# A change to a kernel

A Trainium2 kernel in Tile. Each change is traced through the code before it is run; then its result is given, and at the end why.

## The inputs

From the reference program:

~~~python
D_MODEL = 1024
BATCH = 1
SEQ = 512
DEPTH = 2
POOL_GROUPS = 4
POOL_WINDOWS = (2, 4, 8, 16)
POOL_WIDTH = 3 * D_MODEL // 8
POOL_GROUP_DIM = POOL_WIDTH // POOL_GROUPS
CONV_WIDTH = 3 * D_MODEL // 8
HEAD_DIM = 64
DIL_CONFIGS = ((128, 1), (512, 4), (2048, 16))
HEADS_PER_GROUP = 4
ATTN_HEADS = HEADS_PER_GROUP * len(DIL_CONFIGS)
ATTN_WIDTH = ATTN_HEADS * HEAD_DIM
ATTN_OUT_WIDTH = HEADS_PER_GROUP * HEAD_DIM
ROT_DIM = HEAD_DIM // 4
ROPE_THETA = 500000.0
QUERY_BLOCK = 128
N_BRANCHES = 3
IN_SPLITS = (POOL_WIDTH, CONV_WIDTH, CONV_WIDTH, CONV_WIDTH, ATTN_WIDTH, ATTN_WIDTH, ATTN_WIDTH, N_BRANCHES * D_MODEL)
IN_WIDTH = POOL_WIDTH + 3 * CONV_WIDTH + 3 * ATTN_WIDTH + N_BRANCHES * D_MODEL
MEM_LEN = 256
MEM_HEADS = 4
MEM_HEAD_DIM = D_MODEL // 8
MEM_WIDTH = MEM_HEADS * MEM_HEAD_DIM
D_FF = ((8 * D_MODEL // 3 + 127) // 128) * 128
CONV_K = 3
RMS_EPS = 1e-6
GRID_W = 64
CTX_LEN = 256
ROPE_THETA_2 = 10000.0
NORM_EPS = 1e-6
NEG_INF = -1e30
C_V = 64
def setup_inputs(seed=0):
    out = dict(first_inputs(seed))
    for name, value in second_inputs(seed + 1).items():
        if name != "x":
            out[name + "_2"] = value
    return out
def setup_inputs(seed=0):
    import zlib
    import numpy as np
    out = dict(_drawn_inputs(seed))
    spreads = {}
    factors = {'ada_b_2': 5.683,
     'norm_g_2': 3.206,
     'ab_sink_2': 64.0,
     'diff_lambda_2': 8.0,
     'diff_subln_g_2': 8.0,
     'mla_q_norm_g_2': 8.0,
     'mla_kv_norm_g_2': 7.593}
    for name, (base, spread) in spreads.items():
        noise = np.random.default_rng([zlib.crc32(name.encode()), seed]).standard_normal(out[name].shape)
        drawn = base * np.exp(spread * noise) if base else spread * noise
        out[name] = jnp.asarray(drawn.astype(out[name].dtype))
    for name, factor in factors.items():
        out[name] = (out[name] * factor).astype(out[name].dtype)
    return out
~~~

## The kernel

This version passes the check below. Parts that the changes do not touch are left out, as marked.

~~~python
import math
from contextlib import ExitStack
import numpy as np
import concourse.bass as bass
import concourse.tile as tile
from concourse import mybir
from concourse.masks import make_identity
from concourse._compat import with_exitstack
F32 = mybir.dt.float32
R = mybir.dt.float32r
BF = mybir.dt.bfloat16
I32 = mybir.dt.int32
AF = mybir.ActivationFunctionType
ALU = mybir.AluOpType
AX = mybir.AxisListType
PSUM = bass.MemoryType.PSUM
P = 128
S = 512
D = 1024
KC = D // P
DEPTH = 2
NF = 22
EPS = 1e-6
NEG = -1e30
NT = S // P
def f32(ap):
    return ap.bitcast(F32)
class Net:
    def __init__(self, tc, ctx, I, out):
        self.tc, self.nc, self.I, self.out = tc, tc.nc, I, out
        nc = self.nc
        e = ctx.enter_context
        self.const = e(tc.tile_pool(name="const", bufs=1))
        self.ps = e(tc.tile_pool(name="psum", bufs=4, space=PSUM))
        self.sm = e(tc.tile_pool(name="small", bufs=6))
        self.ident = self.const.tile([P, P], F32, name="ident")
        make_identity(nc, self.ident)
        self.identb = self.const.tile([P, P], BF, name="identb")
        nc.vector.tensor_copy(self.identb, self.ident)
        self.mhalf = self.const.tile([P, 8], F32, name="mhalf")
        nc.vector.memset(self.mhalf, -0.5)
    def psum(self):
        return self.ps.tile([P, 2, 512], F32, name="ps")
    def copy(self, out, in_, scale=1.0):
        return self.nc.scalar.activation(out, in_, AF.Copy, scale=scale)
    def sub(self, out, a, b):
        return self.nc.vector.tensor_tensor(out, a, b, op=ALU.subtract)
    def split(self, hi, lo, src):
        self.copy(hi, src)
        self.sub(lo, src, f32(hi))
    def wload(self, src):
        n = src.shape[1]
        raw = self.rawp.tile([P, 1024], F32, name="raw")
        hi = self.wp.tile([P, 1024], R, name="whi")
        lo = self.wp.tile([P, 1024], R, name="wlo")
        self.nc.sync.dma_start(raw[:, :n], src)
        self.split(hi[:, :n], lo[:, :n], raw[:, :n])
        return hi, lo
    def mm3(self, ps, l, r, first, last):
        mm = self.nc.tensor.matmul
        mm(ps, lhsT=l[0], rhs=r[0], start=first, stop=False)
        mm(ps, lhsT=l[0], rhs=r[1], start=False, stop=False)
        mm(ps, lhsT=l[1], rhs=r[0], start=False, stop=last)
    def gain(self, row):
        g = self.gp.tile([P, D], F32, name="g")
        self.nc.sync.dma_start(g, row.partition_broadcast(P))
        return g
    def rstd(self, ms, n=1):
        r = self.sm.tile([P, 8], F32, name="rstd")
        self.nc.gpsimd.tensor_scalar(r[:, :n], ms, 1.0, EPS, op0=ALU.mult, op1=ALU.add)
        self.nc.gpsimd.tensor_tensor(r[:, :n], r[:, :n], self.mhalf[:, :n], op=ALU.pow)
        return r[:, :n]
    def meansq(self, src, n=D):
        ms = self.sm.tile([P, 1], F32, name="ms")
        junk = self.t2.tile([P, D], BF, name="t2")
        self.nc.scalar.activation(junk[:, :n], src, AF.Square, scale=n ** -0.5, accum_out=ms)
        return ms
    def to_T(self, src, hT, t):
        ps = self.psum()
        for kc in range(KC):
            self.nc.tensor.transpose(ps[:, kc // 4, (kc % 4) * P : (kc % 4 + 1) * P], src[:, kc * P : (kc + 1) * P], self.ident)
        for h in range(2):
            v = ps[:, h].rearrange("p (k t) -> p k t", k=4)
            sl = (slice(None), slice(4 * h, 4 * h + 4), slice(t * P, (t + 1) * P))
            self.split(hT[0][sl], hT[1][sl], v)
    def prenorm(self, x, g, hT, t, shift=None):
        r = self.rstd(self.meansq(x))
        h = self.big.tile([P, D], F32, name="big")
        self.nc.vector.scalar_tensor_tensor(h, x, r, g, op0=ALU.mult, op1=ALU.mult)
        if shift is not None:
            self.nc.vector.tensor_tensor(h, h, shift, op=ALU.add)
        self.to_T(h, hT, t)
    def postnorm(self, x, y, g):
        r = self.rstd(self.meansq(y))
        yg = self.big.tile([P, D], F32, name="big")
        self.nc.vector.tensor_tensor(yg, y, g, op=ALU.mult)
        self.nc.vector.scalar_tensor_tensor(x, yg, r, x, op0=ALU.mult, op1=ALU.add)
    def new_hT(self, n=S):
        return (self.hp.tile([P, KC, n], R, name="hThi"), self.hp.tile([P, KC, n], R, name="hTlo"))
    def projT(self, ps, unit, hT, kcs, col=0, n=S, w=P, off=0, first=True, last=True):
        for i, kc in enumerate(kcs):
            c = off + i * col
            self.mm3(ps, (unit[0][:, c : c + w], unit[1][:, c : c + w]), (hT[0][:, kc, :n], hT[1][:, kc, :n]),
                     first and i == 0, last and i == len(kcs) - 1)
    def out_part(self, acts, wsrc, ntile, yps, first, last, epi):
        nc = self.nc
        units = [self.wload(w) for w in wsrc]
        for t in range(ntile):
# ... lines 109 to 117 left out
            elif first:
                yps[t] = self.u4.tile([P, D], F32, name="u4")
# ... lines 120 to 124 left out
    def setup1(self):
        nc, I = self.nc, self.I
        c = self.const
        self.x = []
        xv = I["x"].rearrange("(j b) d -> b j d", b=4)
        for b in range(4):
            t = c.tile([P, D], F32, name=f"x{b}")
            nc.sync.dma_start(t, xv[b])
            self.x.append(t)
    def rope1(self):
        nc, I = self.nc, self.I
        c = self.c1
        self.cos2 = c.tile([P, 4, 16], F32, name="cos2")
        self.sin2 = c.tile([P, 4, 16], F32, name="sin2")
        with self.tc.tile_pool(name="ropetmp", bufs=1) as tp:
            pi = tp.tile([P, 4], I32, name="pi")
            nc.sync.dma_start(pi, I["positions"].rearrange("o (p b) -> (o p) b", b=4))
            pf = tp.tile([P, 4], F32, name="pf")
            nc.vector.tensor_copy(pf, pi)
            inv = tp.tile([P, 8], F32, name="inv")
            nc.sync.dma_start(inv, I["inv_freq"].partition_broadcast(P))
            r = tp.tile([P, 4, 8], F32, name="r")
# ... lines 147 to 153 left out
            n = tp.tile([P, 4, 8], F32, name="n")
# ... lines 155 to 162 left out
            a = tp.tile([P, 4, 8], F32, name="a")
# ... lines 164 to 169 left out
    def consts1(self):
        nc, I, c = self.nc, self.I, self.c1
        self.mask0 = c.tile([P, 7 * P], BF, name="mask0")
        self.mask12 = c.tile([P, 2 * P], BF, name="mask12")
        with self.tc.tile_pool(name="masktmp", bufs=1) as tp:
            m = tp.tile([P, 9 * P], F32, name="m")
            nc.sync.dma_start(m, I["mask1"])
            nc.vector.tensor_copy(self.mask0, m[:, : 7 * P])
            nc.vector.tensor_copy(self.mask12, m[:, 7 * P :])
        self.poolc = c.tile([P, 3, 2, 17], F32, name="poolc")
        nc.sync.dma_start(self.poolc, I["poolc"])
    def tok_proj(self, hT, wsrc, ntile, n, evac, nk=KC):
        half = (ntile + 1) // 2
        pss = [self.psum() for _ in range(half)]
        for u in range((nk + 1) // 2):
            w = self.wload(wsrc[u])
            for k in range(min(2, nk - 2 * u)):
                kc = 2 * u + k
                for t in range(ntile):
                    self.mm3(pss[t // 2][:, t % 2, :n], (hT[0][:, kc, t * P : (t + 1) * P], hT[1][:, kc, t * P : (t + 1) * P]),
                             (w[0][:, k * n : k * n + n], w[1][:, k * n : k * n + n]), kc == 0, kc == nk - 1)
        for i, ps in enumerate(pss):
            evac(i, ps)
    def attn1(self, l, p, hT, oT):
        nc, I = self.nc, self.I
        W = I["w_qkv"]
        work = self.work
        sc = 64 ** -0.5
        vt = work.tile([P, 4, 384], F32, name="vt")
        toks = []
        for w in range(2):
            tok = work.tile([P, 4, 384], F32, name="tok")
            self.tok_proj(hT, W[l, p, w], 4, 384, lambda i, ps, tok=tok: self.copy(tok[:, 2 * i : 2 * i + 2], ps[:, :, :384]))
            U = tok.rearrange("p b (h d) -> p b h d", d=64)
            A = work.tile([P, 4, 6, 16], F32, name="ropeA")
            B = work.tile([P, 4, 6, 16], F32, name="ropeB")
# ... lines 206 to 212 left out
            toks.append(tok)
        self.tok_proj(hT, W[l, p, 2], 4, 384, lambda i, ps: self.copy(vt[:, 2 * i : 2 * i + 2], ps[:, :, :384]))
        T0, T12 = [], []
        for tok in toks:
            ps = self.psum()
            for b in range(4):
                nc.tensor.transpose(ps[:, 0, b * P : (b + 1) * P], tok[:, b, 0:P], self.ident)
            t0 = self.qk.tile([P, 2, 512], R, name="qk")
            self.split(t0[:, 0], t0[:, 1], ps[:, 0])
            T0.append(t0)
            ps = self.psum()
            for g in range(2):
                for b in range(4):
                    nc.tensor.transpose(ps[:, g, b * P : (b + 1) * P], tok[:, b, (g + 1) * P : (g + 2) * P], self.ident)
            t12 = self.qk.tile([P, 2, 512], F32, name="qk")
            nc.vector.tensor_copy(t12, ps)
            T12.append(t12)
        q0, k0 = T0
        q12, k12 = T12
        pso = self.psum()
        for half in range(2):
            PTs = [work.tile([P, 6, 256], F32, name="PT", bufs=2) for _ in range(2)]
            for b in (2 * half, 2 * half + 1):
                for hl in range(2):
                    rows = slice(64 * hl, 64 * hl + 64)
                    qs = slice(b * P, (b + 1) * P)
                    ps = self.psum()
                    self.mm3(ps[:, 0], (q0[rows, 0, qs], q0[rows, 1, qs]), (k0[rows, 0], k0[rows, 1]), True, False)
                    nc.tensor.matmul(ps[:, 0], lhsT=self.identb, rhs=self.mask0[:, (3 - b) * P : (7 - b) * P], start=False, stop=True)
                    for g in range(2):
# ... lines 243 to 247 left out
                    pt = self.psum()
                    for k in range(6):
                        nc.tensor.transpose(pt[:, k // 4, (k % 4) * P : (k % 4 + 1) * P], Pt[:, k * P : (k + 1) * P], self.ident)
                    dst = PTs[hl][:, :, (b % 2) * P : (b % 2 + 1) * P]
                    src = pt.rearrange("p a b -> p (a b)")[:, :768].rearrange("p (k q) -> p k q", k=6)
                    if hl:
                        self.copy(dst, src)
                    else:
                        nc.vector.tensor_copy(dst, src)
            mm = nc.tensor.matmul
# ... lines 258 to 268 left out
    def softmax(self, sv, n, scale, sink=None):
        nc = self.nc
        m = self.sm.tile([P, 1], F32, name="m")
        nc.vector.reduce_max(m, sv, axis=AX.X)
        nm = self.sm.tile([P, 1], F32, name="nm")
        nc.vector.tensor_scalar(nm, m, -scale, None, op0=ALU.mult)
        Pt = self.work.tile([P, 768], F32, name="P", bufs=2)
        den = self.sm.tile([P, 1], F32, name="den")
        nc.scalar.activation(Pt[:, :n], sv, AF.Exp, bias=nm, scale=scale, accum_out=den)
        nc.vector.reciprocal(den, den)
        nc.gpsimd.tensor_scalar(Pt[:, :n], Pt[:, :n], den, 1.0, op0=ALU.mult, op1=ALU.mult)
        return Pt
    def shifts(self, dst, src, k):
        if k in (1, 2):
            return [(dst[:, k:4, :], src[:, 0 : 4 - k, :]), (dst[:, 0:k, 1:], src[:, 4 - k : 4, : P - 1])]
        j = k // 4
        return [(dst[:, :, j:], src[:, :, : P - j])]
    def conv3(self, c, u, w):
        nc = self.nc
        nc.scalar.activation(c, u, AF.Identity, scale=w[:, 2:3])
        for k in (1, 2):
            for d, s in self.shifts(c, u, k):
                nc.vector.scalar_tensor_tensor(d, s, w[:, 2 - k : 3 - k], d, op0=ALU.mult, op1=ALU.add)
    def mix1(self, l):
        tc, nc, I = self.tc, self.nc, self.I
        with ExitStack() as ctx:
            e = ctx.enter_context
            self.wp = e(tc.tile_pool(name="w", bufs=4))
            self.gp = e(tc.tile_pool(name="g", bufs=2))
            self.u4 = e(tc.tile_pool(name="u4", bufs=8))
            self.t2 = e(tc.tile_pool(name="t2", bufs=7))
            work = e(tc.tile_pool(name="cw", bufs=1))
            g = self.gain(I["norm_mix_pre"][l])
            hT = self.new_hT()
            with tc.tile_pool(name="big", bufs=2) as self.big:
# ... lines 304 to 306 left out
            with tc.tile_pool(name="attn", bufs=1) as self.work, tc.tile_pool(name="qk", bufs=4) as self.qk:
                for p in range(2):
                    oT.append(self.u4.tile([P, 2, 512], R, name="u4"))
                    self.attn1(l, p, hT, oT[p])
            cw = work.tile([P, 3, 3], F32, name="cw")
            nc.sync.dma_start(cw, I["conv_b_w"][l])
            pscale = work.tile([P, 3], F32, name="pscale")
            nc.sync.dma_start(pscale, I["pool_scale"][l])
            bT = []
            for c in range(3):
# ... lines 317 to 319 left out
                bx = self.t2.tile([P, 4, P], F32, name="t2")
                self.copy(bx, ua[:, 0].rearrange("p (b j) -> p b j", b=4))
                u = self.t2.tile([P, 4, P], F32, name="t2")
                nc.vector.tensor_tensor(u, bx, ua[:, 1].rearrange("p (b j) -> p b j", b=4), op=ALU.mult)
                cv = self.t2.tile([P, 4, P], F32, name="t2")
# ... lines 325 to 329 left out
                t = self.u4.tile([P, 2, 512], R, name="u4")
# ... lines 331 to 333 left out
            for c in range(3):
                ps = self.psum()
                self.projT(ps[:, 0], self.wload(I["w_pool"][l, c]), hT, range(KC), col=P)
                u = self.t2.tile([P, 4, P], F32, name="t2")
                self.copy(u, ps[:, 0].rearrange("p (b j) -> p b j", b=4))
                cur, keep = u, []
                for i, k in enumerate((1, 2, 4, 8)[: c + 2]):
                    nxt = self.t2.tile([P, 4, P], F32, name="t2")
# ... lines 342 to 346 left out
                t = self.t2.tile([P, 4, P], F32, name="t2")
# ... lines 348 to 352 left out
                tt = self.u4.tile([P, 2, 512], R, name="u4")
# ... lines 354 to 359 left out
            for c in range(3):
# ... lines 361 to 364 left out
                t = self.u4.tile([P, 2, 512], R, name="u4")
                self.scaled_split(t, ps[:, 0], pscale[:, c : c + 1])
                aT.append(t)
            mp = e(tc.tile_pool(name="mT", bufs=KC))
            self.big = e(tc.tile_pool(name="big", bufs=2))
            mT = []
            for d in range(KC):
# ... lines 372 to 375 left out
                for br in range(3):
                    ps = self.psum()
                    self.projT(ps[:, 0], self.wload(I["w_gate"][l, br * KC + d]), hT, range(KC), col=P)
                    th = self.t2.tile([P, 512], F32, name="t2")
# ... lines 380 to 384 left out
                    n = self.t2.tile([P, 512], F32, name="t2")
# ... lines 386 to 389 left out
                t = mp.tile([P, 2, 512], R, name="mT")
# ... lines 391 to 400 left out
    def mem1(self, l):
        tc, nc, I = self.tc, self.nc, self.I
        with ExitStack() as ctx:
            e = ctx.enter_context
            self.wp = e(tc.tile_pool(name="w", bufs=5))
            self.gp = e(tc.tile_pool(name="g", bufs=2))
            self.u4 = e(tc.tile_pool(name="u4", bufs=8))
            self.t2 = e(tc.tile_pool(name="t2", bufs=2))
            self.big = e(tc.tile_pool(name="big", bufs=2))
            mp = e(tc.tile_pool(name="mem", bufs=1))
            g = self.gain(I["norm_memkv"][l])
            mT = (mp.tile([P, KC, 256], R, name="mThi"), mp.tile([P, KC, 256], R, name="mTlo"))
            for t in range(2):
                m = self.big.tile([P, D], F32, name="big")
                nc.sync.dma_start(m, I["mem"][t * P : (t + 1) * P])
                self.prenorm(m, g, mT, t)
            kT = mp.tile([P, 4, 2, 256], R, name="kT")
# ... lines 418 to 422 left out
            V = (mp.tile([P, 2, 512], R, name="Vhi"), mp.tile([P, 2, 512], R, name="Vlo"))
# ... lines 424 to 429 left out
            qT = [self.u4.tile([P, 2, 512], R, name="u4") for _ in range(4)]
            oT = [self.u4.tile([P, 2, 512], R, name="u4") for _ in range(4)]
            for half in range(2):
                cs = slice(half * 256, half * 256 + 256)
                PT = (mp.tile([P, 8, 256], R, name="PThi"), mp.tile([P, 8, 256], R, name="PTlo"))
# ... lines 435 to 439 left out
                for t in (2 * half, 2 * half + 1):
# ... lines 441 to 445 left out
                    Pt = self.big.tile([P, 4, 256], F32, name="big")
# ... lines 447 to 463 left out
    def softmax4(self, Pt, sv, scale, nsink=None, group=4):
        nc = self.nc
        m = self.sm.tile([P, 4], F32, name="m4")[:, :group]
        nc.vector.reduce_max(m, sv, axis=AX.X)
        nm = self.sm.tile([P, 4], F32, name="nm4")[:, :group]
        nc.vector.tensor_scalar(nm, m, -scale, None, op0=ALU.mult)
        if nsink is not None:
            nc.vector.tensor_tensor(nm, nm, nsink, op=ALU.min)
        den = self.sm.tile([P, 4], F32, name="den4")[:, :group]
        for h in range(group):
            nc.scalar.activation(Pt[:, h], sv[:, h], AF.Exp, bias=nm[:, h : h + 1], scale=scale, accum_out=den[:, h : h + 1])
        if nsink is not None:
            es = self.sm.tile([P, 4], F32, name="es4")[:, :group]
            nc.vector.tensor_tensor(es, nm, nsink, op=ALU.subtract)
            nc.scalar.activation(es, es, AF.Exp)
            nc.vector.tensor_tensor(den, den, es, op=ALU.add)
        nc.vector.reciprocal(den, den)
        for h in range(group):
            nc.gpsimd.tensor_scalar(Pt[:, h], Pt[:, h], den[:, h : h + 1], 1.0, op0=ALU.mult, op1=ALU.mult)
    def ffn1(self, l):
        tc, nc, I = self.tc, self.nc, self.I
        last_layer = l == DEPTH - 1
        with ExitStack() as ctx:
            e = ctx.enter_context
            self.wp = e(tc.tile_pool(name="w", bufs=6))
            self.gp = e(tc.tile_pool(name="g", bufs=2))
            self.u4 = e(tc.tile_pool(name="u4", bufs=10))
            self.t2 = e(tc.tile_pool(name="t2", bufs=6))
            self.big = e(tc.tile_pool(name="big", bufs=2))
            cp = e(tc.tile_pool(name="cw", bufs=1))
            cw = cp.tile([P, NF, 3], F32, name="cw")
# ... lines 495 to 507 left out
            for n in (5, 5, 5, 4, 3):
                acts = []
                for f in range(f0, f0 + n):
# ... lines 511 to 513 left out
                    c = self.t2.tile([P, 4, P], F32, name="t2")
# ... lines 515 to 517 left out
                    a = self.t2.tile([P, 512], F32, name="t2")
                    nc.vector.tensor_tensor(a, cf, ps[:, 1], op=ALU.mult)
                    t = self.u4.tile([P, 2, 512], R, name="u4")
# ... lines 521 to 531 left out
    def reorder(self):
        nc = self.nc
        d = self.dram.tile([S, D], F32, name="xd")
        for b in range(4):
            nc.sync.dma_start(d[b * P : (b + 1) * P], self.x[b])
        for t in range(4):
            for b in range(4):
                nc.sync.dma_start(self.x[t][32 * b : 32 * b + 32], d[b * P + 32 * t : b * P + 32 * t + 32])
    def scaled_split(self, t, ps, s):
        full = self.t2.tile([P, 512], F32, name="t2")
        self.nc.scalar.activation(full, ps, AF.Identity, scale=s)
        self.split(t[:, 0], t[:, 1], full)
    def ada_setup(self):
        nc, I = self.nc, self.I
        raw = self.const.tile([P, 2, KC], F32, name="craw")
        nc.sync.dma_start(raw[:, 0], I["c_2"].rearrange("o (k p) -> p (o k)", p=P))
        nc.sync.dma_start(raw[:, 1], I["c_ctx_2"].rearrange("(k p) -> p k", p=P))
        self.cT = self.const.tile([P, KC, 32], F32, name="cT")
        nc.gpsimd.memset(self.cT, 0.0)
        nc.scalar.activation(self.cT[:, :, 0:2].rearrange("p k r -> p r k"), raw, AF.Silu)
        self.ada = [self.dram.tile([2, 6 * D], F32, name=f"ada{l}") for l in range(DEPTH)]
    def ada_rows(self, l, pool):
        nc, I = self.nc, self.I
        W = I["ada_w_2"][l]
        bias = pool.tile([P, 3, 512], F32, name="adab")
# ... lines 557 to 561 left out
        for s in range(3):
            ps = self.psum()[:, 0]
            for kc in range(KC):
                for u in range(2):
                    raw = pool.tile([P, 1024], F32, name="adaw", bufs=3)
# ... lines 567 to 574 left out
    def ada_row(self, l, row, i):
        t = self.gp.tile([P, D], F32, name="g")
        self.nc.sync.dma_start(t, self.ada[l][row, i * D : (i + 1) * D].partition_broadcast(P))
        return t
    def mod_gain(self, l, gi, row, i):
        g = self.gain(self.I["norm_g_2"][l, gi])
        sc = self.ada_row(l, row, i + 1)
        self.nc.vector.scalar_tensor_tensor(g, sc, 1.0, g, op0=ALU.add, op1=ALU.mult)
        return g, self.ada_row(l, row, i)
    def gate_gain(self, l, gi, row, i):
        g = self.gain(self.I["norm_g_2"][l, gi])
        ga = self.ada_row(l, row, i)
        self.nc.vector.tensor_tensor(g, g, ga, op=ALU.mult)
        return g
    def setup2(self):
        nc, I = self.nc, self.I
        c = self.xcp
        self.xc = []
        for t in range(2):
            x = self.xcp.tile([P, D], F32, name=f"xc{t}")
# ... lines 595 to 597 left out
        for n, w in (("cos_ab", 64), ("sin_ab", 64), ("cos_c", 32), ("sin_c", 32)):
            t = c.tile([P, 4, w], F32, name=n)
            nc.sync.dma_start(t, I[n])
            self.tabs[n] = t
        self.mask2 = c.tile([P, 2 * P], BF, name="mask2")
        with self.tc.tile_pool(name="masktmp", bufs=1) as tp:
            m = tp.tile([P, 2 * P], F32, name="m")
            nc.sync.dma_start(m, I["mask2"])
            nc.vector.tensor_copy(self.mask2, m)
            lv = tp.tile([P, 2, 2, 64], F32, name="lv")
            nc.sync.dma_start(lv, I["diff_lambda_2"].rearrange("e r d -> (e r d)").partition_broadcast(P))
            pr = tp.tile([P, 2, 64], F32, name="pr")
            nc.vector.tensor_tensor(pr, lv[:, :, 0], lv[:, :, 1], op=ALU.mult)
            e2 = tp.tile([P, 2], F32, name="e2")
            nc.vector.reduce_sum(e2, pr, axis=AX.X)
            nc.scalar.activation(e2, e2, AF.Exp)
            self.nlam = c.tile([P, 1], F32, name="nlam")
# ... lines 615 to 617 left out
        self.sink = c.tile([P, 8], F32, name="sink")
        nc.sync.dma_start(self.sink, I["ab_sink_2"].rearrange("e h -> (e h)").partition_broadcast(P))
        self.nsink = c.tile([P, 8], F32, name="nsink")
        nc.vector.tensor_scalar(self.nsink, self.sink, -1.0, None, op0=ALU.mult)
        self.subln = c.tile([P, P], F32, name="subln")
        nc.sync.dma_start(self.subln, I["diff_subln_g_2"].rearrange("e d -> (e d)").partition_broadcast(P))
        nc.vector.tensor_scalar(self.subln, self.subln, 1.0 - lam_init, None, op0=ALU.mult)
    def rope2(self, U, cos, sin, nh, dim):
        nc = self.nc
        q = dim // 4
        A = self.work.tile([P, 4, 64], F32, name="ropeA", bufs=1)[:, :nh, :dim]
        B = self.work.tile([P, 4, 64], F32, name="ropeB", bufs=1)[:, :nh, :dim]
# ... lines 630 to 637 left out
    def transposed(self, tok, col, ntile, pool, name, w=P):
        ps = self.psum().rearrange("p a b -> p (a b)")
        for t in range(ntile):
            self.nc.tensor.transpose(ps[:w, t * P : (t + 1) * P], tok[:, t, col : col + w], self.ident)
        r = pool.tile([P, 2, ntile * P], R, name=name)
        self.split(r[:w, 0], r[:w, 1], ps[:w, : ntile * P])
        return r
    def ab_proj(self, hT, i):
        tok = self.work.tile([P, 6, 256], F32, name="tok")
        v = self.work.tile([P, 6, P], F32, name="v", bufs=2)
        def evac(i, ps):
            self.copy(tok[:, 2 * i : 2 * i + 2], ps[:, :, 0:256])
            self.nc.vector.tensor_copy(v[:, 2 * i : 2 * i + 2], ps[:, :, 256:384])
        self.tok_proj(hT, self.I["ab_w_in_2"][i], 6, 384, evac)
        for t in range(4):
            self.rope2(tok[:, t].rearrange("p (h d) -> p h d", d=64), self.tabs["cos_ab"][:, t], self.tabs["sin_ab"][:, t], 4, 64)
        return tok, v
    def probs(self, sv, n, scale, sink=None):
        nc = self.nc
        m = self.sm.tile([P, 1], F32, name="m")
        nc.vector.reduce_max(m, sv, axis=AX.X)
        nm = self.sm.tile([P, 1], F32, name="nm")
        nc.vector.tensor_scalar(nm, m, -scale, None, op0=ALU.mult)
        if sink is not None:
            nc.vector.tensor_tensor(nm, nm, self.nsink[:, sink : sink + 1], op=ALU.min)
        Pt = self.work.tile([P, 1024], F32, name="P", bufs=3)[:, :n]
        den = self.sm.tile([P, 1], F32, name="den")
        nc.scalar.activation(Pt, sv, AF.Exp, bias=nm, scale=scale, accum_out=den)
        if sink is not None:
            es = self.sm.tile([P, 1], F32, name="es")
            nc.scalar.activation(es, self.sink[:, sink : sink + 1], AF.Exp, bias=nm)
            nc.vector.tensor_tensor(den, den, es, op=ALU.add)
        nc.vector.reciprocal(den, den)
        return Pt, den
    def norm_probs(self, Pt, r):
        self.nc.gpsimd.tensor_scalar(Pt, Pt, r, 1.0, op0=ALU.mult, op1=ALU.mult)
    def transposed_probs(self, Pt, nk, dst, eng):
        pt = self.psum().rearrange("p a b -> p (a b)")
        for k in range(nk):
            self.nc.tensor.transpose(pt[:, k * P : (k + 1) * P], Pt[:, k * P : (k + 1) * P], self.ident)
        src = pt[:, : nk * P].rearrange("p (k q) -> p k q", k=nk)
        if eng:
            self.copy(dst, src)
        else:
            self.nc.vector.tensor_copy(dst, src)
    def diff_head(self, h, hT, oB):
        nc, work = self.nc, self.work
        tok, v = self.ab_proj(hT, h)
# ... lines 686 to 688 left out
        for t in range(6):
            q = slice(t * P, (t + 1) * P)
            nk = 6 if t < 4 else 2
            Ps = []
            pc = None
            for m in range(2):
                rows = slice(64 * m, 64 * m + 64)
                ql = (qT[rows, 0, q], qT[rows, 1, q])
                ps = self.psum()
                if t < 4:
                    self.mm3(ps[:, 0], ql, (kT[rows, 0, :512], kT[rows, 1, :512]), True, True)
                    self.mm3(ps[:, 1, :256], ql, (kT[rows, 0, 512:], kT[rows, 1, 512:]), True, True)
                    sv = ps.rearrange("p a b -> p (a b)")[:, :768]
                else:
                    self.mm3(ps[:, 0, :256], ql, (kT[rows, 0, 512:], kT[rows, 1, 512:]), True, True)
                    sv = ps[:, 0, :256]
                Ps.append(self.probs(sv, nk * P, sc))
            (p1, r1), (p2, r2) = Ps
            self.norm_probs(p1, r1)
            nc.vector.tensor_tensor(r2, r2, self.nlam, op=ALU.mult)
            nc.vector.scalar_tensor_tensor(p1, p2, r2, p1, op0=ALU.mult, op1=ALU.add)
            PT = work.tile([P, 6, P], F32, name="PTA", bufs=2)
# ... lines 711 to 714 left out
            ms = self.sm.tile([P, 1], F32, name="ms")
            junk = self.t2.tile([P, D], BF, name="t2")[:, :P]
# ... lines 717 to 719 left out
    def window_heads(self, hT, oT_of):
        nc, work = self.nc, self.work
        sc = 64 ** -0.5
        tok, kk = self.ab_proj(hT, 4)
# ... lines 724 to 727 left out
        tok, v = self.ab_proj(hT, 5)
# ... lines 729 to 731 left out
        for t in range(4):
            q = slice(t * P, (t + 1) * P)
            k0, k1 = max(t - 1, 0), min(t + 2, 4)
            nl = k1 - k0
            nk = nl + 2
            for gp in range(2):
                PTs = []
                for kv in range(2):
                    rows = slice(64 * kv, 64 * kv + 64)
                    PT = work.tile([P, 5, 2, P], F32, name="PTA", bufs=2)
                    for gi in range(2):
                        qT = qs[2 * gp + gi]
                        ql = (qT[rows, 0, q], qT[rows, 1, q])
                        ps = self.psum()
                        c0 = 512 - nl * P
                        self.mm3(ps[:, 0, c0:], ql, (kT[rows, 0, k0 * P : k1 * P], kT[rows, 1, k0 * P : k1 * P]), True, False)
                        if t > 0:
                            mm(ps[:, 0, c0 : c0 + P], lhsT=self.identb, rhs=self.mask2[:, 0:P], start=False, stop=t == 3)
                        if t < 3:
                            mm(ps[:, 0, 512 - P :], lhsT=self.identb, rhs=self.mask2[:, P:], start=False, stop=True)
                        self.mm3(ps[:, 1, :256], ql, (kT[rows, 0, 512:], kT[rows, 1, 512:]), True, True)
                        Pt, r = self.probs(ps.rearrange("p a b -> p (a b)")[:, c0:768], nk * P, sc, sink=4 * kv + 2 * gp + gi)
                        self.norm_probs(Pt, r)
                        self.transposed_probs(Pt, nk, PT[:, :nk, gi], kv)
                    PTs.append(PT)
                o = self.psum()[:, 0, :256]
                for k in range(nk):
                    kt = k0 + k if k < nl else 4 + k - nl
                    for kv in range(2):
                        mm(o[64 * kv : 64 * kv + 64], lhsT=v[:, kt, 64 * kv : 64 * kv + 64], rhs=PTs[kv][:, k].rearrange("p g q -> p (g q)"),
                           start=k == 0, stop=k == nk - 1)
                ov = o.rearrange("p (g q) -> p g q", g=2)
                gs = slice(2 * gp, 2 * gp + 2)
                self.split(oT[0][:, gs, q], oT[1][:, gs, q], ov)
        for t in range(4, 6):
            q = slice(t * P, (t + 1) * P)
            PTs = []
            for kv in range(2):
                rows = slice(64 * kv, 64 * kv + 64)
                ps = self.psum()
                sv = ps.rearrange("p a (b k) -> p (a b) k", b=2)
                for g in range(4):
                    self.mm3(sv[:, g], (qs[g][rows, 0, q], qs[g][rows, 1, q]), (kT[rows, 0, 512:], kT[rows, 1, 512:]), True, True)
                Pt = work.tile([P, 1024], F32, name="P", bufs=3).rearrange("p (g k) -> p g k", g=4)
                self.softmax4(Pt, sv, sc, nsink=self.nsink[:, 4 * kv : 4 * kv + 4])
                pt = self.psum()
                for k in range(2):
                    for g in range(4):
                        nc.tensor.transpose(pt[:, k, g * P : (g + 1) * P], Pt[:, g, k * P : (k + 1) * P], self.ident)
                PT = work.tile([P, 2, 512], F32, name="PTA", bufs=2)
                self.copy(PT, pt)
                PTs.append(PT)
            o = self.psum()[:, 0]
            for k in range(2):
# ... lines 786 to 789 left out
    def mix_ab(self):
        tc, nc, I = self.tc, self.nc, self.I
        xs = self.x + self.xc
        with ExitStack() as ctx:
            e = ctx.enter_context
            self.t2 = e(tc.tile_pool(name="t2", bufs=2))
            hT = self.new_hT(768)
            with tc.tile_pool(name="g", bufs=4) as self.gp, tc.tile_pool(name="big", bufs=2) as self.big:
# ... lines 798 to 801 left out
            with ExitStack() as c2:
                e = c2.enter_context
                self.wp = e(tc.tile_pool(name="w", bufs=4))
                self.qk = e(tc.tile_pool(name="qk", bufs=5))
                self.work = e(tc.tile_pool(name="attn", bufs=1))
                oB = self.work.tile([P, 4, 6, P], F32, name="oB")
# ... lines 808 to 817 left out
            self.wp = e(tc.tile_pool(name="w", bufs=5))
            self.u4 = e(tc.tile_pool(name="u4", bufs=6))
            self.gp = e(tc.tile_pool(name="g", bufs=3))
            self.big = e(tc.tile_pool(name="big", bufs=2))
            self.b2_out(0, 1, 2, [(oT[0][:, k], oT[1][:, k]) for k in range(KC)], I["ab_w_out_2"], xs)
    def b2_out(self, l, gi, i, acts, W, xs):
        gx = self.gate_gain(l, gi, 0, i)
        gc = self.gate_gain(l, gi, 1, i) if len(xs) > 4 else None
        Wo = W.rearrange("(k p) d -> k p d", p=P)
        yps = {}
        for part in range(2):
            ks = range(4 * part, 4 * part + 4)
            self.out_part([acts[k] for k in ks], [Wo[k] for k in ks], len(xs), yps, part == 0, part == 1,
                          lambda t, y: self.postnorm(xs[t], y, gx if t < 4 else gc))
    def ffn2(self, l, xs, w, parts, nact):
        tc, nc, I = self.tc, self.nc, self.I
        nt = len(xs)
        with ExitStack() as ctx:
            e = ctx.enter_context
            self.t2 = e(tc.tile_pool(name="t2", bufs=2))
            hT = self.new_hT(nt * P)
            self.big = e(tc.tile_pool(name="big", bufs=2))
            with tc.tile_pool(name="g", bufs=4) as self.gp:
# ... lines 841 to 844 left out
            self.wp = e(tc.tile_pool(name="w", bufs=w))
            self.gp = e(tc.tile_pool(name="g", bufs=2))
            self.u4 = e(tc.tile_pool(name="y", bufs=nt))
            ap = e(tc.tile_pool(name="act", bufs=nact))
            sp = e(tc.tile_pool(name="sp", bufs=2 if nt > 4 else 3))
# ... lines 850 to 854 left out
            for n in parts:
                acts = []
                for f in range(f0, f0 + n):
# ... lines 858 to 864 left out
                    s = sp.tile([P, nt * P], F32, name="s")
# ... lines 866 to 870 left out
                    a = ap.tile([P, 2, nt * P], R, name="a")
# ... lines 872 to 878 left out
    def mla_latents(self, hx, hc, lat):
        nc, I = self.nc, self.I
        work = self.work
        gq = work.tile([P, 384], F32, name="gq")
        nc.sync.dma_start(gq, I["mla_q_norm_g_2"].rearrange("e d -> (e d)").partition_broadcast(P))
        gk = work.tile([P, 256], F32, name="gk")
        nc.sync.dma_start(gk, I["mla_kv_norm_g_2"].rearrange("e d -> (e d)").partition_broadcast(P))
        qlT = (lat.tile([P, 3, 512], R, name="qlhi"), lat.tile([P, 3, 512], R, name="qllo"))
        klT = (lat.tile([P, 2, 768], R, name="klhi"), lat.tile([P, 2, 768], R, name="kllo"))
        krs = work.tile([P, 6, 96], F32, name="krs")
        nc.gpsimd.memset(krs, 0.0)
        def norm_T(src, n, g, dst, t):
            r = self.rstd(self.meansq(src, n))
            tok = work.tile([P, 384], F32, name="lat", bufs=2)[:, :n]
            nc.vector.scalar_tensor_tensor(tok, src, r, g, op0=ALU.mult, op1=ALU.mult)
            ps = self.psum()[:, 0]
            for c in range(n // P):
                nc.tensor.transpose(ps[:, c * P : (c + 1) * P], tok[:, c * P : (c + 1) * P], self.ident)
            q = slice(t * P, (t + 1) * P)
            self.split(dst[0][:, :, q], dst[1][:, :, q], ps[:, :n].rearrange("p (c q) -> p c q", c=n // P))
        def kv_evac(t0):
            def f(i, ps):
                for j in range(2):
                    t = t0 + 2 * i + j
                    nc.vector.tensor_copy(krs[:, t, 64:96], ps[:, j, 256:288])
                    if t < 4:
                        self.rope2(krs[:, t : t + 1, 64:96], self.tabs["cos_c"][:, t], self.tabs["sin_c"][:, t], 1, 32)
                    norm_T(ps[:, j, :256], 256, gk, klT, t)
            return f
        def q_evac(i, ps):
            for j in range(2):
                norm_T(ps[:, j, :384], 384, gq, qlT, 2 * i + j)
# ... lines 911 to 913 left out
        ps = self.psum().rearrange("p a b -> p (a b)")
        for t in range(6):
            nc.tensor.transpose(ps[:96, t * P : (t + 1) * P], krs[:, t], self.ident)
        kr = (lat.tile([P, 768], R, name="krhi"), lat.tile([P, 768], R, name="krlo"))
        self.split(kr[0][64:96], kr[1][64:96], ps[64:96, :768])
        return qlT, klT, kr
    def mix_mla(self):
        tc, nc, I = self.tc, self.nc, self.I
        mm = nc.tensor.matmul
        sc = 96 ** -0.5
        with ExitStack() as ctx:
            e = ctx.enter_context
            lat = e(tc.tile_pool(name="lat", bufs=1))
            with ExitStack() as c2:
                e = c2.enter_context
                self.t2 = e(tc.tile_pool(name="t2", bufs=2))
                hp = e(tc.tile_pool(name="hT1", bufs=1))
                hx = (hp.tile([P, KC, 512], R, name="hxhi"), hp.tile([P, KC, 512], R, name="hxlo"))
                hc = (hp.tile([P, KC, 256], R, name="hchi"), hp.tile([P, KC, 256], R, name="hclo"))
                with tc.tile_pool(name="g", bufs=4) as self.gp, tc.tile_pool(name="big", bufs=2) as self.big:
# ... lines 934 to 939 left out
                self.wp = e(tc.tile_pool(name="w", bufs=4))
                self.work = e(tc.tile_pool(name="latw", bufs=1))
# ... lines 942 to 944 left out
            with ExitStack() as c2:
                e = c2.enter_context
                self.wp = e(tc.tile_pool(name="w", bufs=3))
                self.work = work = e(tc.tile_pool(name="attn", bufs=1))
                qp = e(tc.tile_pool(name="q", bufs=4))
                kTs = []
                for i in range(2):
                    kT = (work.tile([P, 2, 768], R, name=f"kThi{i}"), work.tile([P, 2, 768], R, name=f"kTlo{i}"))
# ... lines 953 to 956 left out
                for grp in range(4):
                    tok = work.tile([P, 4, 384], F32, name="tok")
# ... lines 959 to 964 left out
                    v = work.tile([P, 6, 256], F32, name="v")
# ... lines 966 to 973 left out
                    for pr in range(2):
# ... lines 975 to 982 left out
                        for half in range(2):
                            PTs = []
                            for h in range(2):
                                qT = qTs[2 * pr + h]
                                PT = work.tile([P, 6, 256], F32, name="PT", bufs=2)
                                for tt in range(2):
                                    t = 2 * half + tt
                                    q = slice(t * P, (t + 1) * P)
                                    ql = (qT[:96, 0, q], qT[:96, 1, q])
                                    ps = self.psum()
                                    self.mm3(ps[:, 0], ql, (kT[0][:96, h, :512], kT[1][:96, h, :512]), True, True)
                                    self.mm3(ps[:, 1, :256], ql, (kT[0][:96, h, 512:], kT[1][:96, h, 512:]), True, True)
                                    Pt, r = self.probs(ps.rearrange("p a b -> p (a b)")[:, :768], 768, sc)
                                    self.norm_probs(Pt, r)
                                    self.transposed_probs(Pt, 6, PT[:, :, tt * P : (tt + 1) * P], h)
                                PTs.append(PT)
                            o = self.psum()[:, 0, :256]
                            for k in range(6):
# ... lines 1001 to 1007 left out
            self.t2 = e(tc.tile_pool(name="t2", bufs=2))
            self.wp = e(tc.tile_pool(name="w", bufs=5))
            self.u4 = e(tc.tile_pool(name="u4", bufs=6))
            self.gp = e(tc.tile_pool(name="g", bufs=3))
            self.big = e(tc.tile_pool(name="big", bufs=2))
            self.b2_out(1, 1, 2, [(oT[0][:, k], oT[1][:, k]) for k in range(KC)], I["mla_w_out_2"][0], self.x)
    def run(self, ctx, stop=None):
        tc = self.tc
        e = ctx.enter_context
        self.rawp = e(tc.tile_pool(name="raw", bufs=3))
        self.dram = e(tc.tile_pool(name="dram", bufs=1, space=bass.MemoryType.DRAM))
        self.setup1()
        self.ada_setup()
        with tc.tile_pool(name="const1", bufs=1) as self.c1, tc.tile_pool(name="hT", bufs=1) as self.hp:
# ... lines 1022 to 1028 left out
        with tc.tile_pool(name="xc", bufs=1) as self.xcp:
            self.setup2()
            with tc.tile_pool(name="hT", bufs=1) as self.hp:
# ... lines 1032 to 1037 left out
            with tc.tile_pool(name="hT", bufs=1) as self.hp:
# ... lines 1039 to 1043 left out
    def dump2(self):
        for t in range(4):
            ov = self.out[t * P : (t + 1) * P].rearrange("(j b) d -> b j d", b=4)
            for b in range(4):
                self.nc.sync.dma_start(ov[b], self.x[t][32 * b : 32 * b + 32])
    def dump1(self):
        ov = self.out.rearrange("(j b) d -> b j d", b=4)
        for b in range(4):
            self.nc.sync.dma_start(ov[b], self.x[b])
def _units(W, n):
    K, N = W.shape
    return W.reshape(K // P, P, N // n, n).transpose(2, 1, 0, 3).reshape(N // n, P, K // P * n)
def _pairs(W):
    K, N = W.shape
    return W.reshape(K // 256, 2, P, N).transpose(0, 2, 1, 3).reshape(K // 256, P, 2 * N)
def layout(inp):
    st = lambda f: np.stack([f(l) for l in range(DEPTH)])
    A = {}
# ... lines 1062 to 1075 left out
    def qkv(l):
        ps = []
        for p in range(2):
            for i in (4, 5, 6):
                w = col(l, i)
                ps.append(_pairs(np.concatenate([w[:, (4 * g + 2 * p) * 64 : (4 * g + 2 * p) * 64 + P] for g in range(3)], 1)))
        return np.stack(ps).reshape(2, 3, 4, P, 768)
# ... lines 1083 to 1089 left out
    def poolw(l):
        full = np.zeros((384, 384), np.float32)
        for g in range(4):
            full[96 * g : 96 * g + 96, 96 * g : 96 * g + 96] = inp["pool_w"][l, g]
        t = full.reshape(3, P, 3, P)
        return np.concatenate([t[k, :, c] for k, c in ((0, 0), (1, 0), (0, 1), (1, 1), (2, 1), (1, 2), (2, 2))], 1)
# ... lines 1096 to 1143 left out
    tok = 4 * np.arange(4)[None, :] + np.arange(4)[:, None]
# ... lines 1145 to 1153 left out
def build(nc, arrays, stop=None):
    I = {k: nc.dram_tensor(f"in_{k}_dram", a.shape, mybir.dt.from_np(a.dtype), kind="ExternalInput").ap() for k, a in arrays.items()}
    out = nc.dram_tensor("out_0_dram", (S, D), F32, kind="ExternalOutput").ap()
    with tile.TileContext(nc) as tc, ExitStack() as ctx:
        Net(tc, ctx, I, out).run(ctx, stop)
def kernel(**inputs):
    import concourse.bacc as _bacc
    from concourse.bass_utils import run_bass_kernel_spmd as _run
    arrays = layout({k: np.asarray(v) for k, v in inputs.items()})
    nc = _bacc.Bacc("TRN2", target_bir_lowering=False, num_devices=1)
    build(nc, arrays)
    r = _run(nc, [{f"in_{k}_dram": a for k, a in arrays.items()}], core_ids=[0])
    return r.results[0]["out_0_dram"].reshape(1, S, D)
~~~

## The check

Each version is built for the chip and then run in the instruction-level simulator with its race detector on. The run must end, and the outputs must be finite and agree with the reference within bounds. A version can fail by a data race, a semaphore race, a deadlock, NaN or inf, wrong values, a read of memory that it has not written, or a refusal by the build. The simulator fills memory that was never written with NaN and refuses most reads of bytes that still belong to an earlier tile. Tile gives a tile its slot at its first write; tiles of one tag take their slots in the order in which the code first writes them, while other ready work may be reordered; a deadlock over slots is found when the kernel is built.

## Change 1, to the kernel above

~~~diff
--- before.py
+++ after.py
@@ -25,13 +25,17 @@
 NT = S // P
 def f32(ap):
     return ap.bitcast(F32)
+class _Tag:
+    def __init__(self, pool, bufs):
+        self.pool, self.bufs = pool, bufs
+    def tile(self, shape, dtype, name):
+        return self.pool.tile(shape, dtype, name=name, bufs=self.bufs)
 class Net:
     def __init__(self, tc, ctx, I, out):
         self.tc, self.nc, self.I, self.out = tc, tc.nc, I, out
         nc = self.nc
         e = ctx.enter_context
         self.const = e(tc.tile_pool(name="const", bufs=1))
-        self.ps = e(tc.tile_pool(name="psum", bufs=4, space=PSUM))
         self.sm = e(tc.tile_pool(name="small", bufs=6))
         self.ident = self.const.tile([P, P], F32, name="ident")
         make_identity(nc, self.ident)
@@ -39,8 +43,14 @@
         nc.vector.tensor_copy(self.identb, self.ident)
         self.mhalf = self.const.tile([P, 8], F32, name="mhalf")
         nc.vector.memset(self.mhalf, -0.5)
-    def psum(self):
-        return self.ps.tile([P, 2, 512], F32, name="ps")
+    def psum(self, tag="ps"):
+        tag = tag if tag in self.pools else "ps"
+        return self.pools[tag].tile([P, 2, 512], F32, name=tag)
+    def psum_pools(self, ctx, **bufs):
+        pool = ctx.enter_context(self.tc.tile_pool(name="psum", bufs=1, space=PSUM))
+        self.pools = {}
+        for tag, n in bufs.items():
+            self.pools[tag] = _Tag(pool, n)
     def copy(self, out, in_, scale=1.0):
         return self.nc.scalar.activation(out, in_, AF.Copy, scale=scale)
     def sub(self, out, a, b):
@@ -179,16 +189,15 @@
         self.poolc = c.tile([P, 3, 2, 17], F32, name="poolc")
         nc.sync.dma_start(self.poolc, I["poolc"])
     def tok_proj(self, hT, wsrc, ntile, n, evac, nk=KC):
-        half = (ntile + 1) // 2
-        pss = [self.psum() for _ in range(half)]
-        for u in range((nk + 1) // 2):
-            w = self.wload(wsrc[u])
-            for k in range(min(2, nk - 2 * u)):
-                kc = 2 * u + k
-                for t in range(ntile):
-                    self.mm3(pss[t // 2][:, t % 2, :n], (hT[0][:, kc, t * P : (t + 1) * P], hT[1][:, kc, t * P : (t + 1) * P]),
+        ws = [self.wload(wsrc[u]) for u in range((nk + 1) // 2)]
+        for i in range((ntile + 1) // 2):
+            ps = self.psum()
+            for kc in range(nk):
+                w, k = ws[kc // 2], kc % 2
+                for j in range(min(2, ntile - 2 * i)):
+                    t = 2 * i + j
+                    self.mm3(ps[:, j, :n], (hT[0][:, kc, t * P : (t + 1) * P], hT[1][:, kc, t * P : (t + 1) * P]),
                              (w[0][:, k * n : k * n + n], w[1][:, k * n : k * n + n]), kc == 0, kc == nk - 1)
-        for i, ps in enumerate(pss):
             evac(i, ps)
     def attn1(self, l, p, hT, oT):
         nc, I = self.nc, self.I
@@ -196,7 +205,7 @@
         work = self.work
         sc = 64 ** -0.5
         vt = work.tile([P, 4, 384], F32, name="vt")
-        toks = []
+        T0, T12 = [], []
         for w in range(2):
             tok = work.tile([P, 4, 384], F32, name="tok")
             self.tok_proj(hT, W[l, p, w], 4, 384, lambda i, ps, tok=tok: self.copy(tok[:, 2 * i : 2 * i + 2], ps[:, :, :384]))
@@ -210,10 +219,6 @@
                 tt(B[:, b, :, 0:8], U[:, b, :, 8:16], self.sin2[:, b, 0:8].unsqueeze(1).to_broadcast([P, 6, 8]), op=ALU.mult)
                 tt(B[:, b, :, 8:16], U[:, b, :, 0:8], self.sin2[:, b, 8:16].unsqueeze(1).to_broadcast([P, 6, 8]), op=ALU.mult)
                 tt(U[:, b, :, 0:16], A[:, b], B[:, b], op=ALU.add)
-            toks.append(tok)
-        self.tok_proj(hT, W[l, p, 2], 4, 384, lambda i, ps: self.copy(vt[:, 2 * i : 2 * i + 2], ps[:, :, :384]))
-        T0, T12 = [], []
-        for tok in toks:
             ps = self.psum()
             for b in range(4):
                 nc.tensor.transpose(ps[:, 0, b * P : (b + 1) * P], tok[:, b, 0:P], self.ident)
@@ -227,6 +232,7 @@
             t12 = self.qk.tile([P, 2, 512], F32, name="qk")
             nc.vector.tensor_copy(t12, ps)
             T12.append(t12)
+        self.tok_proj(hT, W[l, p, 2], 4, 384, lambda i, ps: self.copy(vt[:, 2 * i : 2 * i + 2], ps[:, :, :384]))
         q0, k0 = T0
         q12, k12 = T12
         pso = self.psum()
@@ -236,7 +242,7 @@
                 for hl in range(2):
                     rows = slice(64 * hl, 64 * hl + 64)
                     qs = slice(b * P, (b + 1) * P)
-                    ps = self.psum()
+                    ps = self.psum("S")
                     self.mm3(ps[:, 0], (q0[rows, 0, qs], q0[rows, 1, qs]), (k0[rows, 0], k0[rows, 1]), True, False)
                     nc.tensor.matmul(ps[:, 0], lhsT=self.identb, rhs=self.mask0[:, (3 - b) * P : (7 - b) * P], start=False, stop=True)
                     for g in range(2):
@@ -245,7 +251,7 @@
                         nc.tensor.matmul(o, lhsT=self.identb, rhs=self.mask12[:, g * P : (g + 1) * P], start=False, stop=True)
                     sv = ps.rearrange("p a b -> p (a b)")[:, :768]
                     Pt = self.softmax(sv, 768, sc)
-                    pt = self.psum()
+                    pt = self.psum("T")
                     for k in range(6):
                         nc.tensor.transpose(pt[:, k // 4, (k % 4) * P : (k % 4 + 1) * P], Pt[:, k * P : (k + 1) * P], self.ident)
                     dst = PTs[hl][:, :, (b % 2) * P : (b % 2 + 1) * P]
@@ -672,7 +678,7 @@
     def norm_probs(self, Pt, r):
         self.nc.gpsimd.tensor_scalar(Pt, Pt, r, 1.0, op0=ALU.mult, op1=ALU.mult)
     def transposed_probs(self, Pt, nk, dst, eng):
-        pt = self.psum().rearrange("p a b -> p (a b)")
+        pt = self.psum("T").rearrange("p a b -> p (a b)")
         for k in range(nk):
             self.nc.tensor.transpose(pt[:, k * P : (k + 1) * P], Pt[:, k * P : (k + 1) * P], self.ident)
         src = pt[:, : nk * P].rearrange("p (k q) -> p k q", k=nk)
@@ -694,7 +700,7 @@
             for m in range(2):
                 rows = slice(64 * m, 64 * m + 64)
                 ql = (qT[rows, 0, q], qT[rows, 1, q])
-                ps = self.psum()
+                ps = self.psum("S")
                 if t < 4:
                     self.mm3(ps[:, 0], ql, (kT[rows, 0, :512], kT[rows, 1, :512]), True, True)
                     self.mm3(ps[:, 1, :256], ql, (kT[rows, 0, 512:], kT[rows, 1, 512:]), True, True)
@@ -742,7 +748,7 @@
                     for gi in range(2):
                         qT = qs[2 * gp + gi]
                         ql = (qT[rows, 0, q], qT[rows, 1, q])
-                        ps = self.psum()
+                        ps = self.psum("S")
                         c0 = 512 - nl * P
                         self.mm3(ps[:, 0, c0:], ql, (kT[rows, 0, k0 * P : k1 * P], kT[rows, 1, k0 * P : k1 * P]), True, False)
                         if t > 0:
@@ -768,13 +774,13 @@
             PTs = []
             for kv in range(2):
                 rows = slice(64 * kv, 64 * kv + 64)
-                ps = self.psum()
+                ps = self.psum("S")
                 sv = ps.rearrange("p a (b k) -> p (a b) k", b=2)
                 for g in range(4):
                     self.mm3(sv[:, g], (qs[g][rows, 0, q], qs[g][rows, 1, q]), (kT[rows, 0, 512:], kT[rows, 1, 512:]), True, True)
                 Pt = work.tile([P, 1024], F32, name="P", bufs=3).rearrange("p (g k) -> p g k", g=4)
                 self.softmax4(Pt, sv, sc, nsink=self.nsink[:, 4 * kv : 4 * kv + 4])
-                pt = self.psum()
+                pt = self.psum("T")
                 for k in range(2):
                     for g in range(4):
                         nc.tensor.transpose(pt[:, k, g * P : (g + 1) * P], Pt[:, g, k * P : (k + 1) * P], self.ident)
@@ -989,7 +995,7 @@
                                     t = 2 * half + tt
                                     q = slice(t * P, (t + 1) * P)
                                     ql = (qT[:96, 0, q], qT[:96, 1, q])
-                                    ps = self.psum()
+                                    ps = self.psum("S")
                                     self.mm3(ps[:, 0], ql, (kT[0][:96, h, :512], kT[1][:96, h, :512]), True, True)
                                     self.mm3(ps[:, 1, :256], ql, (kT[0][:96, h, 512:], kT[1][:96, h, 512:]), True, True)
                                     Pt, r = self.probs(ps.rearrange("p a b -> p (a b)")[:, :768], 768, sc)
@@ -1015,6 +1021,7 @@
         tc = self.tc
         e = ctx.enter_context
         self.rawp = e(tc.tile_pool(name="raw", bufs=3))
+        self.psum_pools(ctx, S=2, T=1, ps=1)
         self.dram = e(tc.tile_pool(name="dram", bufs=1, space=bass.MemoryType.DRAM))
         self.setup1()
         self.ada_setup()
~~~

### Trace

**Step 1. Hunks in order.**
- A: `_Tag` wraps a pool with a per-name `bufs`; `self.ps` (one tag, 4 slots) leaves `__init__`.
- B: `psum(tag="ps")` and `psum_pools` add PSUM tags S, T and ps.
- C: `tok_proj` loads every weight unit first (tags raw, whi, wlo), then fills and evacuates one PSUM tile per pair of token tiles.
- D: `attn1` transposes each `tok` inside the `w` loop; the V projection moves after it (tags tok, qk, vt, ps).
- E: scores in `attn1`, `diff_head`, `window_heads` and `mix_mla` take S.
- F: transposed probabilities in `attn1`, `transposed_probs` and `window_heads` take T.
- G: `run` calls `psum_pools(ctx, S=2, T=1, ps=1)`.

**Step 2. Names and space.** `run` sets `self.pools` after `rawp` and before `setup1`. `__init__` uses only SBUF pools, so no printed `psum()` call precedes it. A tile is [P, 2, 512] fp32 = 4096 bytes per partition, two banks. S 2 + T 1 + ps 1 = 4 tiles = 16384 bytes, exactly the 8 banks that the Trainium skill's PSUM page gives. `bufs=` on a `tile` call already appears at `name="PT", bufs=2`. Names stand in as tags for direct returns, as at `name="u4"`. Space closes.

**Step 3. `tok_proj` indices.** With ntile=4, n=384, nk=8: ws has 4 units. At i=0, kc=0 uses ws[0] columns 0:384 and kc=7 uses ws[3] columns 384:768. j=0,1 give t=0,1, written to `ps[:, j, :n]`; i=1 gives t=2,3. This is the same mapping as `pss[t // 2][:, t % 2, :n]`. At ntile=6, i ends at 2 with t=4,5. `start` is at kc=0 and `stop` at nk-1. The two open groups are in different banks, so one `first_mm` cannot clear the other's bits. Printed calls have even ntile, so both halves are written before `ps[:, :, :384]` is read.

**Step 4. Do four live weight units fit?** whi and wlo have `bufs=4` in `mix1`, in the inner scope of `mix_ab` and in the latent scope of `mix_mla`, and 5 in `mem1`. nk=8 needs 4. Unit 3's split depends on its own DMA, a raw slot and free `whi` and `wlo` slots; raw has 3 slots and each is released by the split. The next call's first unit waits for the last matmul on ws[0], which needs no unit of that next call. The head scope of `mix_mla` has only `bufs=3`; `qlT` has 3 chunks (2 units) and `klT` 2 chunks (1 unit). Calls there are left out, but those latents' depth keeps the count at 2 or fewer. No cycle shows.

**Step 5. `attn1` order.** w=0: ps a for tokens 0,1, copied to tok; ps b for tokens 2,3; rope; ps c transposed and split to qk slot 0; ps d transposed and copied to qk slot 1. Then tok (one slot) is released and w=1 repeats with qk slots 2 and 3. `T0` and `T12` receive the same order as before. Every ps tile is read before the next is written. vt comes next, then `pso`.

`pso` occupies the only ps slot through both halves. Does something between its first write and last read ask for ps? The printed body takes `psum("S")` and `psum("T")` only. PT for half 1 waits for half 0's matmuls into `pso`, already issuable. Lines 243 to 247 and 258 to 268 are left out, though the diff context shows the mask matmul in the first range writing `o`, not a new tag.

**Step 6. S and T.** `diff_head`: m=0 fills S0, m=1 fills S1; `probs` reads each into Pt, and the Exp is the last reader. At t=1, S0 is already free. T is filled from Pt and drained by one copy. PTA has two slots, and its consumer uses ps. `window_heads`: four S/T rounds per gp, then `o` in ps; Pt needs one of three slots per round. `mix_mla`: four rounds, then `o`. None of these holds T while asking for T.

**Step 7. Nested ps use in `mla_latents`.** `kv_evac` runs while tile A of `tok_proj` is live, and `norm_T` asks for ps again. With one slot, B (j=0) cannot be first written until A's j=1 readers finish, and they stand later in the code. Is that a cycle?
- j=1 needs `tensor_copy(krs[:, t, 64:96], ps[:, 1, ...])`, rope2 scratch, ms and rstd (6 slots each), junk t2 (2 slots, released by the Square) and lat (`bufs=2`).
- L0 waits for B's transposes; L1 takes the second lat slot. No j=1 reader reads B or `klT`.
- So A is released after L1 is written. B is filled from L0 and split, C from L1 and split, then D carries the next matmuls. D's readers need L2 and L3, whose slots are free by then.

First-write order A, B, C, D equals code order. `q_evac` has the same shape at width 384. The cycle is absent provided ready work passes the blocked transposes and their `split`; the stated scheduling allows it. The old `attn1` required such passing: the copy into the second tok waited for transposes written after the V projection.

**Step 8. Other ps holders.** `to_T`, `transposed`, `scaled_split` and the pool loop drain each tile before the next. The conv branch reads `ua` through bx and u, neither depending on another ps tile. `ffn1` keeps gate and up in `ps[:, 0]` and `ps[:, 1]` of one tile. Lines 372 to 375 and 380 to 384 of `mix1`, 858 to 864 and 866 to 870 of `ffn2`, and parts of `out_part`, `mem1` and `ada_rows` are left out. A pair of tiles needed together there would deadlock, but nothing printed shows one.

**Step 9. Races and collisions.** Each tile owns two whole banks, so S, T and ps never share one. Slot reuse and cross-engine waits remain generated from the tile accesses. Dtypes and operands are unchanged; GpSimd still touches only SBUF in `norm_probs` and `softmax`.

**Step 10. Weighing.** No printed fault stands. The riskiest access is B's transposes in `norm_T` with a single ps slot. It is closed by `name="lat", bufs=2`, which lets A's last reader proceed without B. The remaining doubt is a pair of `ps` tiles needed together in unseen lines, which would be a deadlock. The forecast is a pass.

Verdict before the run: it passes the check (chance of passing: 80 in 100).

### Result

The version passed the check.

## Why change 1 passed

A near version deadlocked:

~~~text
DeadlockException: Deadlock detected!
Tile whi_556 (needed by I-559, InstActivation from kernel.py::55) is waiting for a slot of tag 'whi' (without tag= or offset=, a tile's tag is its name) of pool 'w' (bufs=4); all of that tag's slots are held by whi_414, whi_420, whi_426, whi_432.
Tile raw_573 (needed by I-576, InstDMACopy from kernel.py::66) is waiting for a slot of tag 'raw' (without tag= or offset=, a tile's tag is its name) of pool 'raw' (bufs=3); all of that tag's slots are held by raw_555, raw_561, raw_567.
[cut]
~~~

From that version to this one:

~~~diff
--- before.py
+++ after.py
@@ -206,5 +206,5 @@
         sc = 64 ** -0.5
         vt = work.tile([P, 4, 384], F32, name="vt")
-        toks = []
+        T0, T12 = [], []
         for w in range(2):
             tok = work.tile([P, 4, 384], F32, name="tok")
@@ -220,8 +220,4 @@
                 tt(B[:, b, :, 8:16], U[:, b, :, 0:8], self.sin2[:, b, 8:16].unsqueeze(1).to_broadcast([P, 6, 8]), op=ALU.mult)
                 tt(U[:, b, :, 0:16], A[:, b], B[:, b], op=ALU.add)
-            toks.append(tok)
-        self.tok_proj(hT, W[l, p, 2], 4, 384, lambda i, ps: self.copy(vt[:, 2 * i : 2 * i + 2], ps[:, :, :384]))
-        T0, T12 = [], []
-        for tok in toks:
             ps = self.psum()
             for b in range(4):
@@ -237,4 +233,5 @@
             nc.vector.tensor_copy(t12, ps)
             T12.append(t12)
+        self.tok_proj(hT, W[l, p, 2], 4, 384, lambda i, ps: self.copy(vt[:, 2 * i : 2 * i + 2], ps[:, :, :384]))
         q0, k0 = T0
         q12, k12 = T12
~~~

The easy place to break is `attn1`, where the one-slot `tok` meets the tag `ps`, which this change cuts from four slots to one. `tok` comes from the pool "attn" with `bufs=1`, so the second `tok` cannot be written until the transposes of the first have read it. Those transposes need a `ps` tile, and tiles of one tag are first written in code order.

The new loop puts both transposes of a `tok`, and the `split` and `tensor_copy` that drain them, before the next `tok_proj`. The only `ps` slot and `tok` are thus free of w=0's tiles when w=1 evacuates.

The near version kept `toks.append(tok)` and transposed after the V projection. There w=1's first `ps` tile waits to be copied into the second `tok`, that copy waits for the first `tok`, and its transposes stand behind further `ps` tiles: a cycle. The message prints the backlog. Four `whi` tiles are held, likely w=1's units, which the unfilled second pair still needs; whi_556 and raw_573 are likely V's first and fourth units. It names neither `tok` nor `ps` in the part shown.

With `bufs=4` the starting kernel escaped: w=1 held two `ps` tiles, V filled and drained the other two, and the transposes took those. The ordering rules come from the task text, the counts from the code.

On a chip. No chip run of this version is shown, and a pass in the simulator leaves that open.

The trace in hindsight. The forecast was right. Step 5 decided it: `ps` c and d drain, "Then tok (one slot) is released and w=1 repeats". Step 7 added that the old order needed the second copy to wait for transposes written after V. Neither step joined that fact to `ps=1`, and step 10 ranked `norm_T` as the riskiest place, so the danger that the near version shows was covered without being named.

Steps 4 to 8 rested partly on left-out lines: the `bufs=3` projections, lines 243 to 247 and 258 to 268 of `attn1`, the end of `diff_head`, the `tok_proj` calls in `mla_latents`, and the bodies of `mix1`, `ffn1` and `ffn2`. The pass settles their open doubt about a second `ps` tile needed at once: the build found no slot cycle.

To carry over. When a PSUM tag is cut to one slot, trace each one-slot SBUF tile filled from it: whatever frees that tile must not need a later tile of the same PSUM tag while an earlier one waits to be copied into the SBUF tile's successor.
